# A change to a kernel

A Trainium2 kernel in Tile for eight cores. Each change is traced through the code before it is run; then its result is given, and at the end why.

## The inputs

From the reference program:

~~~python
D_MODEL = 1024
BATCH = 1
SEQ = 256
DEPTH = 1
N_HEADS = 16
HEAD_DIM = 64
ATTN_W = N_HEADS * HEAD_DIM
Q_BLOCK = 128
LRU_W = D_MODEL
N_LRU_BLOCKS = 16
LRU_BLOCK = LRU_W // N_LRU_BLOCKS
CONV_W = 4
LRU_C = 8.0
N_BRANCHES = 2
IN_COLS = 3 * ATTN_W + N_HEADS + 2 * LRU_W + N_BRANCHES * D_MODEL
SPLITS = (ATTN_W, 2 * ATTN_W, 3 * ATTN_W, 3 * ATTN_W + N_HEADS,
          3 * ATTN_W + N_HEADS + LRU_W, 3 * ATTN_W + N_HEADS + 2 * LRU_W)
N_EXPERTS = 32
TOP_K = 4
D_EXPERT = D_MODEL
SWIGLU_ALPHA = 1.702
SWIGLU_LIMIT = 7.0
EXPERT_BLOCK = 256
RMS_EPS = 1e-6
kernel_name = "hybrid_fox_rglru_moe_block"
_drawn_inputs = setup_float32
def setup_float32(seed: int = 0) -> dict:
    key = jax.random.key(0)
    ks = jax.random.split(key, 24)
    L, D, E, I = DEPTH, D_MODEL, N_EXPERTS, D_EXPERT
    nrm = lambda k, shape, s: jax.random.normal(k, shape, jnp.float32) * s
    u = jax.random.uniform(ks[9], (L, LRU_W), jnp.float32, 0.9, 0.999)
    p = u ** (1.0 / LRU_C)
    return {
        "x": nrm(ks[0], (BATCH, SEQ, D), 1.0),
        "norm1_scale": 1.0 + nrm(ks[1], (L, D), 0.02),
        "w_in": nrm(ks[2], (L, D, IN_COLS), D ** -0.5),
        "f_bias": 2.0 + nrm(ks[3], (L, N_HEADS), 0.5),
        "gate_bias": nrm(ks[4], (L, N_BRANCHES * D), 0.02),
        "conv_w": nrm(ks[5], (L, CONV_W, LRU_W), CONV_W ** -0.5),
        "conv_b": nrm(ks[6], (L, LRU_W), 0.02),
        "rg_wa": nrm(ks[7], (L, N_LRU_BLOCKS, LRU_BLOCK, LRU_BLOCK), LRU_BLOCK ** -0.5),
        "rg_ba": nrm(ks[8], (L, N_LRU_BLOCKS, LRU_BLOCK), 0.02),
        "rg_wx": nrm(ks[10], (L, N_LRU_BLOCKS, LRU_BLOCK, LRU_BLOCK), LRU_BLOCK ** -0.5),
        "rg_bx": nrm(ks[11], (L, N_LRU_BLOCKS, LRU_BLOCK), 0.02),
        "rg_lambda": jnp.log(p / (1.0 - p)),
        "w_attn_proj": nrm(ks[12], (L, ATTN_W, D), ATTN_W ** -0.5),
        "w_rec_proj": nrm(ks[13], (L, LRU_W, D), LRU_W ** -0.5),
        "w_out": nrm(ks[14], (L, D, D), D ** -0.5),
        "norm2_scale": 1.0 + nrm(ks[15], (L, D), 0.02),
        "router_w": nrm(ks[16], (L, D, E), D ** -0.5),
        "router_b": nrm(ks[17], (L, E), 0.01),
        "moe_w1": nrm(ks[18], (L, E, D, 2 * I), D ** -0.5),
        "moe_b1": nrm(ks[19], (L, E, 2 * I), 0.02),
        "moe_w2": nrm(ks[20], (L, E, I, D), I ** -0.5),
        "moe_b2": nrm(ks[21], (L, E, D), 0.02),
        "final_norm_scale": 1.0 + nrm(ks[22], (D,), 0.02),
    }
def setup_float32(seed=0):
    import zlib
    import numpy as np
    out = dict(_drawn_inputs(seed))
    spreads = {}
    factors = {'gate_bias': 10.237,
     'rg_ba': 15.421,
     'rg_bx': 10.443,
     'moe_b1': 5.281,
     'moe_b2': 6.088,
     'final_norm_scale': 22.706}
    for name, (base, spread) in spreads.items():
        noise = np.random.default_rng([zlib.crc32(name.encode()), seed]).standard_normal(out[name].shape)
        drawn = base * np.exp(spread * noise) if base else spread * noise
        out[name] = __import__('jax').numpy.asarray(drawn.astype(out[name].dtype))
    for name, factor in factors.items():
        out[name] = (out[name] * factor).astype(out[name].dtype)
    return out
def setup_inputs():
    return {k: jnp.asarray(v).astype(jnp.bfloat16) for k, v in setup_float32(0).items()}
~~~

## The kernel

This version passes the check below.

~~~python
import numpy as np
import concourse.bass as bass
import concourse.tile as tile
from concourse import mybir
from concourse.kernels.custom_comms.mesh import (
    tile_mesh_allgather_device,
    tile_mesh_reducescatter_device,
)
ACT = mybir.ActivationFunctionType
ALU = mybir.AluOpType
AX = mybir.AxisListType
BF = mybir.dt.bfloat16
F32 = mybir.dt.float32
CORES = ("core_a", "core_b", "hbm")
G8 = [list(range(8))]
CAP = 64
NW = 26
QD = 3
EPS = 1e-6
def input_shard_spec():
    return {
        "f_bias": (None, CORES),
        "conv_w": (None, None, CORES),
        "conv_b": (None, CORES),
        "rg_wa": (None, CORES, None, None),
        "rg_ba": (None, CORES, None),
        "rg_wx": (None, CORES, None, None),
        "rg_bx": (None, CORES, None),
        "rg_lambda": (None, CORES),
        "w_attn_proj": (None, None, CORES),
        "w_rec_proj": (None, None, CORES),
        "w_out": (None, None, CORES),
        "router_w": (None, CORES, None),
        "moe_w1": (None, CORES, None, None),
        "moe_b1": (None, CORES, None),
        "moe_w2": (None, CORES, None, None),
        "moe_b2": (None, CORES, None),
    }
def _after(tc, ins, earlier):
    tc.add_manual_dep(ins.ins, earlier.ins.name,
                      mybir.DependencyInfo(mybir.DependencyClass.Sync, mybir.DependencyReason.DATA))
def kernel(tc, ins, outs):
    nc = tc.nc
    mm = nc.tensor.matmul
    act = nc.scalar.activation
    V = nc.vector
    G = nc.gpsimd
    ET = mybir.EngineType
    pid = nc.sync.partition_id()
    pid_v = nc.vector.partition_id()
    LNEXP = "natural_log_exp_and_others"
    with (
        tc.sbuf_pool(name="wpool", bufs=NW) as wpool,
        tc.sbuf_pool(name="cpool", bufs=1) as cp,
        tc.sbuf_pool(name="bpool", bufs=1) as bp,
    ):
        mixer = tc.sbuf_pool(name="mixer", bufs=1)
        sp = mixer.__enter__()
        nc.scalar.preload_act_table_set(LNEXP)
        ms = tc.manual_schedule(engines={ET.PE, ET.Activation, ET.DVE, ET.SP})
        ms.__enter__()
        x_ap = ins["x"][0]
        xt = sp.tile([128, 2, 1024], BF, name="xt", tag="t4a")
        for m in range(2):
            nc.sync.dma_start(out=xt[:, m, :], in_=x_ap[m * 128:m * 128 + 128, :])
        win_ap = ins["w_in"][0].rearrange("(c p) n -> p c n", p=128)
        win = {}
        def load_win(nm, off):
            t = sp.tile([128, 8, 128], BF, name=f"win_{nm}")
            nc.sync.dma_start(out=t[:], in_=win_ap[:, :, bass.ds(pid * 128 + off, 128)])
            win[nm] = t
        load_win("xr", 3088)
        wf = sp.tile([128, 8, 2], BF, name="wf")
        nc.sync.dma_start(out=wf[:], in_=win_ap[:, :, bass.ds(pid * 2 + 3072, 2)])
        load_win("q", 0)
        load_win("k", 1024)
        load_win("v", 2048)
        load_win("yr", 4112)
        pr2 = cp.tile([32, 128], BF, name="pr2")
        V.memset(pr2[:], 0.0)
        gb_ap = ins["gate_bias"][0].rearrange("(g c) -> g c", g=2)
        nc.sync.dma_start(out=pr2[8:10, :], in_=gb_ap[:, bass.ds(pid * 128, 128)])
        nc.sync.dma_start(out=pr2[10:11, :], in_=ins["norm2_scale"][:, bass.ds(pid * 128, 128)])
        load_win("ga", 5136)
        load_win("gr", 6160)
        wproj = {}
        for nm in ("w_attn_proj", "w_rec_proj", "w_out"):
            t = bp.tile([128, 8, 128], BF, name=nm)
            nc.sync.dma_start(out=t[:], in_=ins[nm][0].rearrange("(p c) n -> p c n", c=8))
            wproj[nm] = t
        xo = bp.tile([128, 2, 128], BF, name="xo")
        nc.sync.dma_start(
            out=xo[:], in_=x_ap.rearrange("(p m) d -> p m d", m=2)[:, :, bass.ds(pid * 128, 128)])
        pr1 = cp.tile([32, 128], BF, name="pr1")
        G.memset(pr1[:], 0.0)
        sm = nc.scalar.dma_start
        row = lambda ap: ap.rearrange("(o p) -> o p", o=1)
        sm(out=pr1[0:8, :], in_=ins["norm1_scale"][0].rearrange("(c p) -> c p", p=128))
        sm(out=pr1[15:16, :], in_=ins["rg_lambda"][:])
        sm(out=pr1[16:17, 0:2], in_=ins["f_bias"][:])
        sm(out=pr1[8:12, :], in_=ins["conv_w"][0])
        sm(out=pr1[12:13, :], in_=ins["conv_b"][:])
        sm(out=pr1[13:14, :], in_=row(ins["rg_ba"][0].rearrange("b j -> (b j)")))
        sm(out=pr1[14:15, :], in_=row(ins["rg_bx"][0].rearrange("b j -> (b j)")))
        wab = cp.tile([128, 2, 64], BF, name="wab")
        sm(out=wab[:, 0, :], in_=ins["rg_wa"][0].rearrange("b i j -> (b i) j"))
        sm(out=wab[:, 1, :], in_=ins["rg_wx"][0].rearrange("b i j -> (b i) j"))
        sm(out=pr2[0:8, :], in_=ins["norm2_scale"][0].rearrange("(c p) -> c p", p=128))
        rw = cp.tile([128, 32], BF, name="rw")
        sm(out=rw[:], in_=ins["router_w"][0])
        rb = cp.tile([1, 32], BF, name="rb")
        sm(out=rb[:], in_=ins["router_b"][:])
        fs4 = cp.tile([4, 256], BF, name="fs4")
        sm(out=fs4[:], in_=ins["final_norm_scale"][:].rearrange("(q c) -> q c", q=4))
        b12 = cp.tile([128, 3072], BF, name="b12")
        sm(out=b12[0:128:32, 0:2048], in_=ins["moe_b1"][0])
        sm(out=b12[0:128:32, 2048:3072], in_=ins["moe_b2"][0])
        ones_t = cp.tile([128, 128], BF, name="ones_t")
        ones = ones_t[:]
        V.memset(ones, 1.0)
        onesf = sp.tile([2, 256], F32, name="onesf")
        V.memset(onesf[:], 1.0)
        nch = sp.tile([128, 256], BF, name="nch")
        V.memset(nch[:], 0.0)
        eps = cp.tile([128, 2], F32, name="eps")
        V.memset(eps[:, 0:1], EPS)
        V.memset(eps[:, 1:2], 1.0 + 1.2e-7)
        def ctile(nm, shape, dt=BF, fill=0.0):
            t = cp.tile(shape, dt, name=nm)
            G.memset(t[:], fill)
            return t
        def pick(ap, op, fill, base, pattern, cm):
            G.affine_select(out=ap, in_=ap, compare_op=op, fill=fill, base=base,
                            pattern=pattern, channel_multiplier=cm)
        ident = ctile("ident", [128, 128])[:]
        pick(ident, ALU.not_equal, 1.0, 0, [[-1, 128]], 1)
        cmask = ctile("cmask", [128, 128])[:]
        pick(cmask, ALU.is_ge, -1e30, 0, [[-1, 128]], 1)
        sel = ctile("sel", [128, 2, 128])
        for h in range(2):
            for q in range(2):
                pick(sel[:, h, :], ALU.not_equal, 1.0, -(h + 32 * q), [[0, 128]], 1)
        identf = ctile("identf", [128, 128], F32)
        pick(identf[:], ALU.not_equal, 1.0, 0, [[-1, 128]], 1)
        utri = ctile("utri", [128, 128], BF, 1.0)[:]
        pick(utri, ALU.is_gt, 0.0, 0, [[1, 128]], -1)
        iot_t = cp.tile([128, CAP], BF, name="iot")
        G.iota(iot_t[:], pattern=[[1, CAP]], base=-256, channel_multiplier=0,
               allow_small_or_imprecise_dtypes=True)
        iot = iot_t[:]
        ident8 = ctile("ident8", [128, 128])[:]
        pick(ident8, ALU.not_equal, 0.125, 0, [[-1, 128]], 1)
        b4f = ctile("b4f", [128, 32, 4], F32, 1.0)
        pick(b4f[:], ALU.is_ge, 0.0, 0, [[-4, 32], [0, 4]], 1)
        pick(b4f[:], ALU.is_ge, 0.0, 3, [[4, 32], [0, 4]], -1)
        b4f = b4f[:].rearrange("p a b -> p (a b)")
        hot4 = ctile("hot4", [4, 32, 4])
        pick(hot4[:], ALU.not_equal, 1.0, 0, [[0, 32], [1, 4]], -1)
        hot4 = hot4[:].rearrange("p a b -> p (a b)")
        mhalf = cp.tile([128, 2], F32, name="mhalf")
        G.memset(mhalf[:], -0.5)
        w1t, w2t = {}, {}
        wq = []
        def wload(out, in_):
            d = nc.sync.dma_start(out=out, in_=in_)
            if len(wq) >= QD:
                _after(tc, d, wq[-QD])
            wq.append(d)
        def load_expert_tile(i):
            e, c = divmod(i, 12)
            if c < 8:
                t = wpool.tile([128, 2048], BF, name=f"w1_{e}_{c}", tag="w")
                wload(t[:], ins["moe_w1"][0, e, c * 128:c * 128 + 128, :])
                w1t[e, c] = t
            else:
                cb = c - 8
                t = wpool.tile([128, 8, 256], BF, name=f"w2_{e}_{cb}", tag="w")
                wload(t[:], ins["moe_w2"][0, e].rearrange("(k p) n -> p k n", p=128)
                      [:, :, cb * 256:cb * 256 + 256])
                w2t[e, cb] = t
        for i in range(NW):
            load_expert_tile(i)
        with tc.psum_pool(name="ps1", bufs=8) as ps:
            bank = lambda nm, shape, dt=F32: ps.tile(shape, dt, name=nm, tag="b")
            pt1 = bank("pt1", [128, 32], BF)
            nc.tensor.transpose(pt1[:], pr1[:], ident[0:32, 0:32])
            pf = cp.tile([128, 32], F32, name="pf")
            V.tensor_copy(pf[:], pt1[:])
            pb = pf
            nfb = cp.tile([2, 1], F32, name="nfb")
            V.tensor_scalar(nfb[:], pf[0:2, 16:17], -1.0, None, ALU.mult)
            lt = cp.tile([128, 4], F32, name="lt")
            lam = pf[:, 15:16]
            act(lt[:, 0:1], lam, ACT.Abs)
            act(lt[:, 1:2], lt[:, 0:1], ACT.Exp, scale=-1.0)
            act(lt[:, 1:2], lt[:, 1:2], ACT.Ln, bias=1.0)
            V.tensor_scalar(lt[:, 2:3], lam, -1.0, 0.0, ALU.mult, ALU.max)
            V.tensor_tensor(lt[:, 1:2], lt[:, 1:2], lt[:, 2:3], ALU.add)
            sp8 = cp.tile([128, 2], F32, name="sp8")
            V.tensor_scalar(sp8[:, 0:1], lt[:, 1:2], -8.0, None, ALU.mult)
            V.tensor_scalar(sp8[:, 1:2], lt[:, 1:2], -16.0, None, ALU.mult)
            dw = cp.tile([128, 4, 128], BF, name="dw")
            for j in range(4):
                G.tensor_scalar(dw[:, j, :], ident, pf[:, 8 + j:9 + j], None, ALU.mult)
            st = sp.tile([128, 4], F32, name="st")
            sq = sp.tile([128, 1024], BF, name="sq", tag="s2a")
            act(sq[:], xt[:, 0, :], ACT.Square, accum_out=st[:, 0:1])
            sq2 = sp.tile([128, 1024], BF, name="sq2", tag="s2b")
            V.scalar_tensor_tensor(sq2[:], xt[:, 1, :], 1.0, xt[:, 1, :], ALU.mult, ALU.mult,
                                   accum_out=st[:, 1:2])
            act(st[:, 2:4], st[:, 0:2], ACT.Ln, scale=1.0 / 1024, bias=eps[:, 0:1])
            act(st[:, 2:4], st[:, 2:4], ACT.Exp, scale=-0.5)
            xs = sp.tile([128, 2, 1024], BF, name="xs")
            for m in range(2):
                V.tensor_scalar(xs[:, m, :], xt[:, m, :], st[:, 2 + m:3 + m], None, ALU.mult)
            xnT = sp.tile([128, 8, 256], BF, name="xnT")
            tps = [bank(f"tp{cg}", [128, 4, 256], BF) for cg in range(2)]
            for c in range(8):
                for m in range(2):
                    nc.tensor.transpose(tps[c // 4][:, c % 4, m * 128:m * 128 + 128],
                                        xs[:, m, c * 128:c * 128 + 128], ident)
            V.tensor_tensor(xnT[:, 0:4, :], tps[0][:],
                            pf[:, 0:4].unsqueeze(2).to_broadcast([128, 4, 256]), ALU.mult)
            for c in range(4, 8):
                act(xnT[:, c, :], tps[1][:, c - 4, :], ACT.Copy, scale=pf[:, c:c + 1])
            def projT(nm, w, n):
                p = bank(f"p_{nm}", [n, 256])
                for c in range(8):
                    mm(p[:], w[:, c, :], xnT[:, c, :], start=c == 0, stop=c == 7)
                return p
            fl = lambda nm, shape=(128, 256): sp.tile(list(shape), F32, name=nm)
            pxr = projT("xr", win["xr"], 128)
            xp = sp.tile([128, 259], BF, name="xp")
            V.memset(xp[:, 0:3], 0.0)
            V.tensor_copy(xp[:, 3:259], pxr[:])
            pfg = projT("f", wf, 2)
            pu = bank("pu", [128, 256])
            for j in range(4):
                mm(pu[:], dw[:, j, :], xp[:, j:j + 256], start=j == 0, stop=j == 3)
            z = sp.tile([2, 4, 256], F32, name="z", tag="t4a")
            act(z[:, 1, :], pfg[:], ACT.Abs, bias=pf[0:2, 16:17])
            act(z[:, 1, :], z[:, 1, :], ACT.Exp, scale=-1.0)
            act(z[:, 1, :], z[:, 1, :], ACT.Ln, bias=1.0)
            V.tensor_scalar(z[:, 2, :], pfg[:], -1.0, nfb[:], ALU.mult, ALU.add)
            u = sp.tile([128, 256], BF, name="u")
            V.tensor_scalar(u[:], pu[:], pf[:, 12:13], None, ALU.add)
            qT = sp.tile([128, 256], BF, name="qT")
            kT = sp.tile([128, 256], BF, name="kT")
            pq = projT("q", win["q"], 128)
            pri = bank("pri", [128, 2, 256])
            for g2 in range(2):
                for b in range(2):
                    bs = slice(b * 64, b * 64 + 64)
                    mm(pri[bs, g2, :], wab[bs, g2, :], u[bs, :], start=g2 == 0, stop=g2 == 1)
            act(qT[:], pq[:], ACT.Copy, scale=0.125)
            pk = projT("k", win["k"], 128)
            V.scalar_tensor_tensor(z[:, 1, :], z[:, 2, :], 0.0, z[:, 1, :], ALU.max, ALU.add)
            V.tensor_tensor_scan(z[:, 3, :], onesf[:], z[:, 1, :], 0.0, ALU.mult, ALU.add)
            V.tensor_copy(nch[0:2, :], z[:, 3, :])
            V.tensor_tensor(nch[32:34, :], z[:, 3, :], nch[0:2, :], ALU.subtract)
            zri = fl("zri", (128, 2, 256))
            for g2 in range(2):
                V.tensor_scalar(zri[:, g2, :], pri[:, g2, :], pf[:, 13 + g2:14 + g2], -80.0,
                                ALU.add, ALU.max)
            V.tensor_copy(kT[:], pk[:])
            act(zri[:], zri[:], ACT.Exp, scale=-1.0)
            act(zri[:], zri[:], ACT.Ln, bias=1.0)
            act(zri[:], zri[:], ACT.Exp, scale=-1.0)
            pay1 = bp.tile([128, 2, 256], BF, name="pay1")
            nmx = sp.tile([128, 4], F32, name="nmx")
            rsum = sp.tile([128, 8], F32, name="rsum")
            P = sp.tile([128, 2, 384], BF, name="P", tag="s2a")
            Pn = sp.tile([128, 2, 384], BF, name="Pn", tag="s2b")
            PT = sp.tile([128, 2, 384], BF, name="PT")
            s = [bank(f"s{h}", [128, 384]) for h in range(2)]
            def score(h, m):
                hs = slice(h * 64, h * 64 + 64)
                n = 128 * (m + 1)
                o = s[h][:, m * 128:m * 128 + n]
                mm(o, qT[hs, m * 128:m * 128 + 128], kT[hs, 0:n], start=True, stop=False)
                mm(o, sel[:, h, :], nch[:, 0:n], start=False, stop=False)
                mm(s[h][:, m * 256:m * 256 + 128], ident, cmask, start=False, stop=True)
                return o
            vt = sp.tile([128, 2, 128], BF, name="vt")
            pv = bank("pv", [128, 2, 128])
            av = bank("av", [128, 256])
            for h in range(2):
                for m in range(2):
                    score(h, m)
            for m in range(2):
                for c in range(8):
                    mm(pv[:, m, :], xnT[:, c, m * 128:m * 128 + 128], win["v"][:, c, :],
                       start=c == 0, stop=c == 7)
            a = fl("a")
            a2 = fl("a2")
            act(a2[:], zri[:, 0, :], ACT.Exp, scale=sp8[:, 1:2])
            act(a2[:], a2[:], ACT.Ln, scale=-1.0, bias=eps[:, 1:2])
            act(a2[:], a2[:], ACT.Exp, scale=0.5)
            act(a[:], zri[:, 0, :], ACT.Exp, scale=sp8[:, 0:1])
            bb = fl("bb")
            for i in range(4):
                h, m = divmod(i, 2)
                n = 128 * (m + 1)
                o = s[h][:, m * 128:m * 128 + n]
                V.tensor_reduce(nmx[:, i:i + 1], o, AX.X, ALU.max, negate=True)
                act(P[:, h, m * 128:m * 128 + n], o, ACT.Exp, bias=nmx[:, i:i + 1],
                    accum_out=rsum[:, i:i + 1])
            V.tensor_tensor(bb[:], zri[:, 1, :], u[:], ALU.mult)
            V.tensor_copy(vt[:], pv[:])
            pyr = projT("yr", win["yr"], 128)
            y2 = fl("y2")
            act(y2[:], pyr[:], ACT.Square)
            for h in range(2):
                for m in range(2):
                    i = h * 2 + m
                    n = 128 * (m + 1)
                    V.reciprocal(rsum[:, 4 + i:5 + i], rsum[:, i:i + 1])
                    V.tensor_scalar(Pn[:, h, m * 128:m * 128 + n], P[:, h, m * 128:m * 128 + n],
                                    rsum[:, 4 + i:5 + i], None, ALU.mult)
            pts = []
            for h in range(2):
                pt = bank(f"pt{h}", [128, 384], BF)
                for j in range(3):
                    nc.tensor.transpose(pt[:, j * 128:j * 128 + 128], Pn[:, h, j * 128:j * 128 + 128], ident)
                pts.append(pt)
            V.memset(a2[:, 0:1], 1.0)
            V.tensor_tensor(bb[:], bb[:], a2[:], ALU.mult)
            for h in range(2):
                V.tensor_copy(PT[:, h, :], pts[h][:])
            for h in range(2):
                hs = slice(h * 64, h * 64 + 64)
                mm(av[hs, :], vt[:, 0, hs], PT[:, h, 0:256], start=True, stop=False)
                mm(av[hs, 128:256], vt[:, 1, hs], PT[:, h, 256:384], start=False, stop=True)
            V.tensor_scalar(y2[:], y2[:], 0.044715, 1.0, ALU.mult, ALU.add)
            V.tensor_tensor(y2[:], y2[:], pyr[:], ALU.mult)
            V.tensor_scalar(y2[:], y2[:], -50.0, None, ALU.max)
            act(y2[:], y2[:], ACT.Exp, scale=-2 * 0.7978845608028654)
            act(y2[:], y2[:], ACT.Ln, bias=1.0)
            act(y2[:], y2[:], ACT.Exp, scale=-1.0)
            h_ = fl("h_")
            V.tensor_tensor_scan(h_[:], a[:], bb[:], 0.0, ALU.mult, ALU.add)
            V.tensor_copy(pay1[:, 0, :], av[:])
            ag1 = [bp.tile([128, 8, 256], BF, name=f"ag1{i}") for i in range(2)]
            tile_mesh_allgather_device(tc, ag1[0][:], pay1[:, 0, :], "R (a b) f -> S (R a) b f",
                                       {"b": 8}, replica_groups=G8)
            V.tensor_tensor(y2[:], y2[:], pyr[:], ALU.mult)
            V.tensor_tensor(pay1[:, 1, :], h_[:], y2[:], ALU.mult)
            tile_mesh_allgather_device(tc, ag1[1][:], pay1[:, 1, :], "R (a b) f -> S (R a) b f",
                                       {"b": 8}, replica_groups=G8)
            pt2 = bank("pt2", [128, 32], BF)
            nc.tensor.transpose(pt2[:], pr2[:], ident[0:32, 0:32])
            pg = cp.tile([128, 32], F32, name="pg")
            V.tensor_copy(pg[:], pt2[:])
            gt2 = bp.tile([128, 2, 256], F32, name="gt2")
            for i, nm in enumerate(("ga", "gr")):
                pgg = projT(nm, win[nm], 128)
                V.tensor_scalar(gt2[:, i, :], pgg[:], pg[:, 8 + i:9 + i], -80.0, ALU.add, ALU.max)
            act(gt2[:], gt2[:], ACT.Exp, scale=-1.0)
            act(gt2[:], gt2[:], ACT.Ln, bias=1.0)
            act(gt2[:], gt2[:], ACT.Exp, scale=-1.0)
            fsp = bank("fsp", [128, 256])
            mm(fsp[:], hot4, fs4[:], start=True, stop=True)
            fsc = cp.tile([128, 256], F32, name="fsc")
            V.tensor_copy(fsc[:], fsp[:])
            rbp = bank("rbp", [128, 32])
            mm(rbp[:], ones[0:1, :], rb[:], start=True, stop=True)
            rbb = cp.tile([128, 32], F32, name="rbb")
            V.tensor_copy(rbb[:], rbp[:])
            twos = cp.tile([128, 64], BF, name="twos")
            V.memset(twos[:], 2.0)
            pa = bank("pa", [128, 256])
            prr = bank("prr", [128, 256])
            for r in range(8):
                mm(pa[:], wproj["w_attn_proj"][:, r, :], ag1[0][:, r, :], start=r == 0, stop=r == 7)
            for r in range(8):
                mm(prr[:], wproj["w_rec_proj"][:, r, :], ag1[1][:, r, :], start=r == 0, stop=r == 7)
            mg = bp.tile([128, 256], BF, name="mg")
            V.tensor_tensor(gt2[:, 0, :], gt2[:, 0, :], pa[:], ALU.mult)
            V.tensor_tensor(gt2[:, 1, :], gt2[:, 1, :], prr[:], ALU.mult)
            V.tensor_tensor(mg[:], gt2[:, 0, :], gt2[:, 1, :], ALU.add)
            mixer.__exit__(None, None, None)
            post = tc.sbuf_pool(name="post", bufs=1, reuse_waits="tile")
            sp = post.__enter__()
            ag2 = bp.tile([128, 8, 256], BF, name="ag2")
            tile_mesh_allgather_device(tc, ag2[:], mg[:], "R (a b) f -> S (R a) b f",
                                       {"b": 8}, replica_groups=G8)
            px = bank("px", [128, 2, 128])
            for m in range(2):
                for r in range(8):
                    mm(px[:, m, :], ag2[:, r, m::2], wproj["w_out"][:, r, :],
                       start=r == 0, stop=r == 7)
            x1 = bp.tile([128, 2, 128], F32, name="x1")
            V.tensor_tensor(x1[:], px[:], xo[:], ALU.add)
            pxT = bank("pxT", [128, 2, 128])
            for m in range(2):
                nc.tensor.transpose(pxT[:, m, :], x1[:, m, :], identf[:])
            pay3 = sp.tile([128, 194], F32, name="pay3")
            act(pay3[:, 0:128].bitcast(BF).rearrange("p (m d) -> p m d", m=2), x1[:], ACT.Copy)
            lp = pay3[:, 128:194].rearrange("p (m k) -> p m k", m=2)
            xh = sp.tile([128, 2, 2, 128], BF, name="xh")
            xsc = sp.tile([128, 2, 128], F32, name="xsc")
            act(xh[:, 0], pxT[:], ACT.Copy, scale=pg[:, 10:11])
            V.tensor_scalar(xsc[:], pxT[:], pg[:, 10:11], None, ALU.mult)
            V.tensor_tensor(xh[:, 1], xsc[:], xh[:, 0], ALU.subtract)
            plg = bank("plg", [128, 2, 32])
            for m in range(2):
                for k in range(2):
                    mm(plg[:, m, :], xh[:, k, m, :], rw[:], start=k == 0, stop=k == 1)
            sqj = sp.tile([128, 2, 128], F32, name="sqj")
            for m in range(2):
                act(sqj[:, m, :], x1[:, m, :], ACT.Square, accum_out=lp[:, m, 32:33])
            V.tensor_copy(lp[:, :, 0:32], plg[:])
            ag3 = sp.tile([128, 8, 194], F32, name="ag3")
            ag3x = ag3[:, :, 0:128].bitcast(BF)
            tile_mesh_allgather_device(tc, ag3[:], pay3[:], "R p f -> S p R f", replica_groups=G8)
            ag3l = ag3[:, :, 128:194].rearrange("p r (m k) -> p m k r", m=2)
            ls = sp.tile([128, 2, 33], F32, name="ls")
            V.tensor_reduce(ls[:, :, 32:33], ag3l[:, :, 32:33, :], AX.X, ALU.add)
            rs2 = sp.tile([128, 2], F32, name="rs2")
            act(rs2[:].unsqueeze(2), ls[:, :, 32:33], ACT.Ln, scale=1.0 / 1024, bias=eps[:, 0:1])
            act(rs2[:], rs2[:], ACT.Exp, scale=-0.5)
            V.tensor_reduce(ls[:, :, 0:32], ag3l[:, :, 0:32, :], AX.X, ALU.add)
            xn2 = sp.tile([128, 2, 1024], BF, name="xn2")
            lg = sp.tile([128, 2, 32], F32, name="lg")
            mx = sp.tile([128, 2, 8], F32, name="mx")
            nmx2 = sp.tile([128, 2], F32, name="nmx2")
            ee = sp.tile([128, 2, 32], F32, name="ee")
            gs = sp.tile([128, 4], F32, name="gs")
            mk4 = sp.tile([128, 2, 4], BF, name="mk4")
            g4 = sp.tile([128, 2, 4], F32, name="g4")
            me = [bass.ds(pid_v * 4, 4)]
            for m in range(2):
                act(xn2[:, m, :].rearrange("p (r d) -> p r d", r=8),
                    ag3x[:, :, m * 128:m * 128 + 128], ACT.Copy, scale=rs2[:, m:m + 1])
            for m in range(2):
                V.scalar_tensor_tensor(lg[:, m, :], ls[:, m, 0:32], rs2[:, m:m + 1], rbb[:],
                                       ALU.mult, ALU.add)
                V.max(mx[:, m, :], lg[:, m, :])
                V.tensor_scalar(mk4[:, m, :], lg[:, m, me[0]], mx[:, m, 3:4], None, ALU.is_ge)
            pp = bank("pp", [128, 2, 4])
            mm(pp[:, 0, :], utri, mk4[:, 0, :], start=True, stop=True)
            mm(pp[:, 1, :], utri, mk4[:, 1, :], start=True, stop=False)
            mm(pp[:, 1, :], ones, mk4[:, 0, :], start=False, stop=True)
            V.tensor_scalar(nmx2[:].unsqueeze(2), mx[:, :, 0:1], -1.0, None, ALU.mult)
            for m in range(2):
                act(ee[:, m, :], lg[:, m, :], ACT.Exp, bias=nmx2[:, m:m + 1])
            nc.scalar.preload_act_table_set("exp_and_others")
            vv = sp.tile([128, 2, 4], BF, name="vv")
            V.scalar_tensor_tensor(vv[:], mk4[:], -256.0, pp[:], ALU.mult, ALU.add)
            S = sp.tile([128, 2, 4, CAP], BF, name="S")
            SG = sp.tile([128, 2, 4, 2, CAP], BF, name="SG")
            for m in range(2):
                V.tensor_tensor(S[:, m], iot.unsqueeze(1).to_broadcast([128, 4, CAP]),
                                vv[:, m, :].unsqueeze(2).to_broadcast([128, 4, CAP]), ALU.is_equal)
            xeT = sp.tile([128, 8, 4 * CAP], BF, name="xeT")
            xgs = [bank(f"xg{cg}", [128, 2, 256]) for cg in range(4)]
            for cg in range(4):
                for c2 in range(2):
                    c = cg * 2 + c2
                    for m in range(2):
                        mm(xgs[cg][:, c2, :], xn2[:, m, c * 128:c * 128 + 128],
                           S[:, m].rearrange("p e j -> p (e j)"), start=m == 0, stop=m == 1)
                if cg % 2 == 0:
                    V.tensor_tensor(xeT[:, cg * 2:cg * 2 + 2, :], xgs[cg][:],
                                    pg[:, cg * 2:cg * 2 + 2].unsqueeze(2).to_broadcast([128, 2, 256]),
                                    ALU.mult)
                else:
                    for c2 in range(2):
                        c = cg * 2 + c2
                        act(xeT[:, c, :], xgs[cg][:, c2, :], ACT.Copy, scale=pg[:, c:c + 1])
            mask = sp.tile([128, 2, 32], F32, name="mask")
            for m in range(2):
                V.tensor_scalar(mask[:, m, :], lg[:, m, :], mx[:, m, 3:4], None, ALU.is_ge)
                V.scalar_tensor_tensor(ee[:, m, :], ee[:, m, :], 1.0, mask[:, m, :], ALU.mult, ALU.mult,
                                       accum_out=gs[:, m:m + 1])
            V.reciprocal(gs[:, 2:4], gs[:, 0:2])
            V.tensor_scalar(gs[:, 2:4], gs[:, 2:4], 0.5, None, ALU.mult)
            for m in range(2):
                V.tensor_scalar(g4[:, m, :], ee[:, m, me[0]], gs[:, 2 + m:3 + m], None, ALU.mult)
            for m in range(2):
                for d in range(2):
                    V.tensor_tensor(SG[:, m, :, d, :], S[:, m],
                                    g4[:, m, :].unsqueeze(2).to_broadcast([128, 4, CAP]), ALU.mult)
            GT = sp.tile([128, 2, 4, 128], BF, name="GT")
            for m in range(2):
                gt = bank(f"gt{m}", [128, 4, 128], BF)
                for e in range(4):
                    nc.tensor.transpose(gt[:, e, :], SG[:, m, e].rearrange("p d j -> p (d j)"), ident)
                V.tensor_copy(GT[:, m], gt[:])
        ms.__exit__(None, None, None)
        for i in range(NW, 48):
            load_expert_tile(i)
        accb = sp.tile([128, 2, 4, 2, 128], BF, name="accb")
        with (
            tc.psum_pool(name="psh", bufs=1) as psh,
            tc.psum_pool(name="psy", bufs=2) as psy,
            tc.psum_pool(name="psa", bufs=1) as psa,
            tc.sbuf_pool(name="hp", bufs=2) as hp,
        ):
            acc = {}
            for hf in range(2):
                for m in range(2):
                    t = psa.tile([128, 4, 128], F32, name=f"acc{hf}{m}")
                    mm(t[:], ident8, ag3x[:, hf::2, m * 128:m * 128 + 128], start=True, stop=False)
                    acc[hf, m] = t
            for e in range(4):
                es = slice(32 * e, 32 * e + 1)
                hg = psh.tile([128, 8, CAP], F32, name="hg")
                hl = psh.tile([128, 8, CAP], F32, name="hl")
                for n in range(16):
                    o = (hg if n < 8 else hl)[:, n % 8, :]
                    mm(o, b12[es, n * 128:n * 128 + 128], ones[es, 0:CAP], start=n % 8 == 0, stop=False)
                for c in range(8):
                    for n in range(16):
                        o = (hg if n < 8 else hl)[:, n % 8, :]
                        mm(o, w1t[e, c][:, n * 128:n * 128 + 128], xeT[:, c, e * CAP:(e + 1) * CAP],
                           start=False, stop=c == 7 and n % 8 == 7)
                g = hp.tile([128, 8, CAP], BF, name="g")
                t = hp.tile([128, 8, CAP], BF, name="t")
                l = hp.tile([128, 8, CAP], BF, name="l")
                ac = hp.tile([128, 8, CAP], BF, name="ac")
                V.tensor_scalar(g[:], hg[:], 7.0, None, ALU.min)
                act(t[:], g[:], ACT.Tanh, scale=0.851)
                V.tensor_scalar(l[:], hl[:], 7.0, -7.0, ALU.min, ALU.max)
                V.scalar_tensor_tensor(g[:], t[:], 1.0, g[:], ALU.add, ALU.mult)
                V.scalar_tensor_tensor(ac[:], l[:], 1.0, g[:], ALU.add, ALU.mult)
                ys = hp.tile([128, 4, 128], BF, name="ys")
                for cb in range(4):
                    y = psy.tile([128, 128], F32, name="y")
                    for hf in range(2):
                        mm(y[hf * 64:hf * 64 + 64, :], twos[es, :],
                           b12[es, 2048 + cb * 256 + hf * 128:2176 + cb * 256 + hf * 128],
                           start=True, stop=False)
                    for k in range(8):
                        for hf in range(2):
                            mm(y[hf * 64:hf * 64 + 64, :], ac[:, k, :],
                               w2t[e, cb][:, k, hf * 128:hf * 128 + 128], start=False, stop=k == 7)
                    V.tensor_copy(ys[:, cb, :], y[:])
                    for hf in range(2):
                        for m in range(2):
                            hs = slice(hf * 64, hf * 64 + 64)
                            mm(acc[hf, m][:, cb, :], GT[hs, m, e, :], ys[hs, cb, :],
                               start=False, stop=e == 3 and cb == 3)
            for m in range(2):
                V.tensor_copy(accb[:, m, :, 0, :], acc[0, m][:])
                act(accb[:, m, :, 1, :], acc[1, m][:], ACT.Copy)
            res = sp.tile([128, 256], BF, name="res")
            tile_mesh_reducescatter_device(
                tc, res[:], accb[:].rearrange("p m q h c -> p (m q h c)"),
                "R (S p) (j c) -> S (p j) c", {"p": 16, "j": 8},
                replica_groups=G8)
            fs = sp.tile([128, 4], F32, name="fst")
            fsq = sp.tile([128, 256], BF, name="fsq")
            act(fsq[:], res[:], ACT.Square, accum_out=fs[:, 0:1])
            pn = psy.tile([128, 1], F32, name="y")
            mm(pn[:], b4f, fs[:, 0:1], start=True, stop=True)
            V.tensor_scalar(fs[:, 1:2], pn[:], 1.0 / 1024, EPS, ALU.mult, ALU.add)
            nc.gpsimd.tensor_tensor(fs[:, 1:2], fs[:, 1:2], mhalf[:, 0:1], ALU.pow)
            fo = sp.tile([128, 256], BF, name="fo")
            V.scalar_tensor_tensor(fo[:], res[:], fs[:, 1:2], fsc[:], ALU.mult, ALU.mult)
            agf = sp.tile([128, 8, 256], BF, name="agf")
            tile_mesh_allgather_device(tc, agf[:], fo[:], "R p f -> S p R f", replica_groups=G8)
            nc.sync.dma_start(
                out=outs[0][:].rearrange("b (s t) (q c) -> (b t q) s c", s=8, q=4), in_=agf[:])
        post.__exit__(None, None, None)
~~~

## The check

Each version is built for the chip and then run in the instruction-level simulator with its race detector on. The run must end, and the outputs must be finite and agree with the reference within bounds. A version can fail by a data race, a semaphore race, a deadlock, NaN or inf, wrong values, a read of memory that it has not written, or a refusal by the build. The simulator fills memory that was never written with NaN and refuses most reads of bytes that still belong to an earlier tile. Tile gives a tile its slot at its first write; tiles of one tag take their slots in the order in which the code first writes them, while other ready work may be reordered; a deadlock over slots is found when the kernel is built.

## Change 1, to the kernel above

~~~diff
--- before.py
+++ after.py
@@ -4,7 +4,7 @@
 from concourse import mybir
 from concourse.kernels.custom_comms.mesh import (
     tile_mesh_allgather_device,
-    tile_mesh_reducescatter_device,
+    tile_mesh_alltoall_device,
 )
 ACT = mybir.ActivationFunctionType
 ALU = mybir.AluOpType
@@ -14,7 +14,7 @@
 CORES = ("core_a", "core_b", "hbm")
 G8 = [list(range(8))]
 CAP = 64
-NW = 26
+NW = 25
 QD = 3
 EPS = 1e-6
 def input_shard_spec():
@@ -56,7 +56,6 @@
     ):
         mixer = tc.sbuf_pool(name="mixer", bufs=1)
         sp = mixer.__enter__()
-        nc.scalar.preload_act_table_set(LNEXP)
         ms = tc.manual_schedule(engines={ET.PE, ET.Activation, ET.DVE, ET.SP})
         ms.__enter__()
         x_ap = ins["x"][0]
@@ -76,8 +75,10 @@
         load_win("k", 1024)
         load_win("v", 2048)
         load_win("yr", 4112)
+        pr1 = cp.tile([32, 128], BF, name="pr1")
         pr2 = cp.tile([32, 128], BF, name="pr2")
-        V.memset(pr2[:], 0.0)
+        G.memset(pr1[:], 0.0)
+        G.memset(pr2[:], 0.0)
         gb_ap = ins["gate_bias"][0].rearrange("(g c) -> g c", g=2)
         nc.sync.dma_start(out=pr2[8:10, :], in_=gb_ap[:, bass.ds(pid * 128, 128)])
         nc.sync.dma_start(out=pr2[10:11, :], in_=ins["norm2_scale"][:, bass.ds(pid * 128, 128)])
@@ -91,8 +92,6 @@
         xo = bp.tile([128, 2, 128], BF, name="xo")
         nc.sync.dma_start(
             out=xo[:], in_=x_ap.rearrange("(p m) d -> p m d", m=2)[:, :, bass.ds(pid * 128, 128)])
-        pr1 = cp.tile([32, 128], BF, name="pr1")
-        G.memset(pr1[:], 0.0)
         sm = nc.scalar.dma_start
         row = lambda ap: ap.rearrange("(o p) -> o p", o=1)
         sm(out=pr1[0:8, :], in_=ins["norm1_scale"][0].rearrange("(c p) -> c p", p=128))
@@ -102,19 +101,12 @@
         sm(out=pr1[12:13, :], in_=ins["conv_b"][:])
         sm(out=pr1[13:14, :], in_=row(ins["rg_ba"][0].rearrange("b j -> (b j)")))
         sm(out=pr1[14:15, :], in_=row(ins["rg_bx"][0].rearrange("b j -> (b j)")))
+        nc.scalar.preload_act_table_set(LNEXP)
         wab = cp.tile([128, 2, 64], BF, name="wab")
-        sm(out=wab[:, 0, :], in_=ins["rg_wa"][0].rearrange("b i j -> (b i) j"))
-        sm(out=wab[:, 1, :], in_=ins["rg_wx"][0].rearrange("b i j -> (b i) j"))
-        sm(out=pr2[0:8, :], in_=ins["norm2_scale"][0].rearrange("(c p) -> c p", p=128))
         rw = cp.tile([128, 32], BF, name="rw")
-        sm(out=rw[:], in_=ins["router_w"][0])
         rb = cp.tile([1, 32], BF, name="rb")
-        sm(out=rb[:], in_=ins["router_b"][:])
         fs4 = cp.tile([4, 256], BF, name="fs4")
-        sm(out=fs4[:], in_=ins["final_norm_scale"][:].rearrange("(q c) -> q c", q=4))
         b12 = cp.tile([128, 3072], BF, name="b12")
-        sm(out=b12[0:128:32, 0:2048], in_=ins["moe_b1"][0])
-        sm(out=b12[0:128:32, 2048:3072], in_=ins["moe_b2"][0])
         ones_t = cp.tile([128, 128], BF, name="ones_t")
         ones = ones_t[:]
         V.memset(ones, 1.0)
@@ -140,6 +132,10 @@
         for h in range(2):
             for q in range(2):
                 pick(sel[:, h, :], ALU.not_equal, 1.0, -(h + 32 * q), [[0, 128]], 1)
+        lg_ = G.dma_start
+        lg_(out=wab[:, 0, :], in_=ins["rg_wa"][0].rearrange("b i j -> (b i) j"))
+        lg_(out=wab[:, 1, :], in_=ins["rg_wx"][0].rearrange("b i j -> (b i) j"))
+        lg_(out=pr2[0:8, :], in_=ins["norm2_scale"][0].rearrange("(c p) -> c p", p=128))
         identf = ctile("identf", [128, 128], F32)
         pick(identf[:], ALU.not_equal, 1.0, 0, [[-1, 128]], 1)
         utri = ctile("utri", [128, 128], BF, 1.0)[:]
@@ -157,8 +153,19 @@
         hot4 = ctile("hot4", [4, 32, 4])
         pick(hot4[:], ALU.not_equal, 1.0, 0, [[0, 32], [1, 4]], -1)
         hot4 = hot4[:].rearrange("p a b -> p (a b)")
+        s16 = ctile("s16", [128, 16])
+        for r in range(8):
+            pick(s16[:], ALU.not_equal, 1.0, -16 * r, [[-1, 16]], 1)
+        wide = ctile("wide", [128, 8 * 129])
+        G.tensor_copy(wide[:].rearrange("p (g x) -> p g x", x=129)[:, :, 0:128:8],
+                      s16[:].unsqueeze(1).to_broadcast([128, 8, 16]))
         mhalf = cp.tile([128, 2], F32, name="mhalf")
         G.memset(mhalf[:], -0.5)
+        lg_(out=rw[:], in_=ins["router_w"][0])
+        lg_(out=rb[:], in_=ins["router_b"][:])
+        lg_(out=fs4[:], in_=ins["final_norm_scale"][:].rearrange("(q c) -> q c", q=4))
+        lg_(out=b12[0:128:32, 0:2048], in_=ins["moe_b1"][0])
+        lg_(out=b12[0:128:32, 2048:3072], in_=ins["moe_b2"][0])
         w1t, w2t = {}, {}
         wq = []
         def wload(out, in_):
@@ -182,11 +189,32 @@
             load_expert_tile(i)
         with tc.psum_pool(name="ps1", bufs=8) as ps:
             bank = lambda nm, shape, dt=F32: ps.tile(shape, dt, name=nm, tag="b")
+            st = sp.tile([128, 4], F32, name="st")
+            sq = sp.tile([128, 1024], BF, name="sq", tag="s2a")
+            act(sq[:], xt[:, 0, :], ACT.Square, accum_out=st[:, 0:1])
+            sq2 = sp.tile([128, 1024], BF, name="sq2", tag="s2b")
+            V.scalar_tensor_tensor(sq2[:], xt[:, 1, :], 1.0, xt[:, 1, :], ALU.mult, ALU.mult,
+                                   accum_out=st[:, 1:2])
+            act(st[:, 2:4], st[:, 0:2], ACT.Ln, scale=1.0 / 1024, bias=eps[:, 0:1])
+            act(st[:, 2:4], st[:, 2:4], ACT.Exp, scale=-0.5)
             pt1 = bank("pt1", [128, 32], BF)
             nc.tensor.transpose(pt1[:], pr1[:], ident[0:32, 0:32])
             pf = cp.tile([128, 32], F32, name="pf")
             V.tensor_copy(pf[:], pt1[:])
             pb = pf
+            xs = sp.tile([128, 2, 1024], BF, name="xs")
+            for m in range(2):
+                V.tensor_scalar(xs[:, m, :], xt[:, m, :], st[:, 2 + m:3 + m], None, ALU.mult)
+            xnT = sp.tile([128, 8, 256], BF, name="xnT")
+            tps = [bank(f"tp{cg}", [128, 4, 256], BF) for cg in range(2)]
+            for c in range(8):
+                for m in range(2):
+                    nc.tensor.transpose(tps[c // 4][:, c % 4, m * 128:m * 128 + 128],
+                                        xs[:, m, c * 128:c * 128 + 128], ident)
+            V.tensor_tensor(xnT[:, 0:4, :], tps[0][:],
+                            pf[:, 0:4].unsqueeze(2).to_broadcast([128, 4, 256]), ALU.mult)
+            for c in range(4, 8):
+                act(xnT[:, c, :], tps[1][:, c - 4, :], ACT.Copy, scale=pf[:, c:c + 1])
             nfb = cp.tile([2, 1], F32, name="nfb")
             V.tensor_scalar(nfb[:], pf[0:2, 16:17], -1.0, None, ALU.mult)
             lt = cp.tile([128, 4], F32, name="lt")
@@ -202,27 +230,6 @@
             dw = cp.tile([128, 4, 128], BF, name="dw")
             for j in range(4):
                 G.tensor_scalar(dw[:, j, :], ident, pf[:, 8 + j:9 + j], None, ALU.mult)
-            st = sp.tile([128, 4], F32, name="st")
-            sq = sp.tile([128, 1024], BF, name="sq", tag="s2a")
-            act(sq[:], xt[:, 0, :], ACT.Square, accum_out=st[:, 0:1])
-            sq2 = sp.tile([128, 1024], BF, name="sq2", tag="s2b")
-            V.scalar_tensor_tensor(sq2[:], xt[:, 1, :], 1.0, xt[:, 1, :], ALU.mult, ALU.mult,
-                                   accum_out=st[:, 1:2])
-            act(st[:, 2:4], st[:, 0:2], ACT.Ln, scale=1.0 / 1024, bias=eps[:, 0:1])
-            act(st[:, 2:4], st[:, 2:4], ACT.Exp, scale=-0.5)
-            xs = sp.tile([128, 2, 1024], BF, name="xs")
-            for m in range(2):
-                V.tensor_scalar(xs[:, m, :], xt[:, m, :], st[:, 2 + m:3 + m], None, ALU.mult)
-            xnT = sp.tile([128, 8, 256], BF, name="xnT")
-            tps = [bank(f"tp{cg}", [128, 4, 256], BF) for cg in range(2)]
-            for c in range(8):
-                for m in range(2):
-                    nc.tensor.transpose(tps[c // 4][:, c % 4, m * 128:m * 128 + 128],
-                                        xs[:, m, c * 128:c * 128 + 128], ident)
-            V.tensor_tensor(xnT[:, 0:4, :], tps[0][:],
-                            pf[:, 0:4].unsqueeze(2).to_broadcast([128, 4, 256]), ALU.mult)
-            for c in range(4, 8):
-                act(xnT[:, c, :], tps[1][:, c - 4, :], ACT.Copy, scale=pf[:, c:c + 1])
             def projT(nm, w, n):
                 p = bank(f"p_{nm}", [n, 256])
                 for c in range(8):
@@ -342,11 +349,11 @@
             V.tensor_copy(pay1[:, 0, :], av[:])
             ag1 = [bp.tile([128, 8, 256], BF, name=f"ag1{i}") for i in range(2)]
             tile_mesh_allgather_device(tc, ag1[0][:], pay1[:, 0, :], "R (a b) f -> S (R a) b f",
-                                       {"b": 8}, replica_groups=G8)
+                                       {"b": 8}, replica_groups=G8, stream="ag10")
             V.tensor_tensor(y2[:], y2[:], pyr[:], ALU.mult)
             V.tensor_tensor(pay1[:, 1, :], h_[:], y2[:], ALU.mult)
             tile_mesh_allgather_device(tc, ag1[1][:], pay1[:, 1, :], "R (a b) f -> S (R a) b f",
-                                       {"b": 8}, replica_groups=G8)
+                                       {"b": 8}, replica_groups=G8, stream="ag11")
             pt2 = bank("pt2", [128, 32], BF)
             nc.tensor.transpose(pt2[:], pr2[:], ident[0:32, 0:32])
             pg = cp.tile([128, 32], F32, name="pg")
@@ -383,7 +390,7 @@
             sp = post.__enter__()
             ag2 = bp.tile([128, 8, 256], BF, name="ag2")
             tile_mesh_allgather_device(tc, ag2[:], mg[:], "R (a b) f -> S (R a) b f",
-                                       {"b": 8}, replica_groups=G8)
+                                       {"b": 8}, replica_groups=G8, stream="ag2")
             px = bank("px", [128, 2, 128])
             for m in range(2):
                 for r in range(8):
@@ -410,9 +417,9 @@
             for m in range(2):
                 act(sqj[:, m, :], x1[:, m, :], ACT.Square, accum_out=lp[:, m, 32:33])
             V.tensor_copy(lp[:, :, 0:32], plg[:])
-            ag3 = sp.tile([128, 8, 194], F32, name="ag3")
+            ag3 = bp.tile([128, 8, 194], F32, name="ag3")
             ag3x = ag3[:, :, 0:128].bitcast(BF)
-            tile_mesh_allgather_device(tc, ag3[:], pay3[:], "R p f -> S p R f", replica_groups=G8)
+            tile_mesh_allgather_device(tc, ag3[:], pay3[:], "R p f -> S p R f", replica_groups=G8, stream="ag3")
             ag3l = ag3[:, :, 128:194].rearrange("p r (m k) -> p m k r", m=2)
             ls = sp.tile([128, 2, 33], F32, name="ls")
             V.tensor_reduce(ls[:, :, 32:33], ag3l[:, :, 32:33, :], AX.X, ALU.add)
@@ -490,19 +497,22 @@
         ms.__exit__(None, None, None)
         for i in range(NW, 48):
             load_expert_tile(i)
-        accb = sp.tile([128, 2, 4, 2, 128], BF, name="accb")
+        accb = bp.tile([128, 4, 2, 256], BF, name="accb")
+        rcv = bp.tile([128, 4, 2, 256], BF, name="rcv")
+        agf = bp.tile([128, 8, 256], BF, name="agf")
         with (
             tc.psum_pool(name="psh", bufs=1) as psh,
             tc.psum_pool(name="psy", bufs=2) as psy,
             tc.psum_pool(name="psa", bufs=1) as psa,
             tc.sbuf_pool(name="hp", bufs=2) as hp,
         ):
-            acc = {}
-            for hf in range(2):
+            acc = []
+            for cb in range(4):
+                t = psa.tile([128, 2, 256], F32, name=f"acc{cb}")
                 for m in range(2):
-                    t = psa.tile([128, 4, 128], F32, name=f"acc{hf}{m}")
-                    mm(t[:], ident8, ag3x[:, hf::2, m * 128:m * 128 + 128], start=True, stop=False)
-                    acc[hf, m] = t
+                    mm(t[:, m, :], ident8, ag3x[:, 2 * cb:2 * cb + 2, m * 128:m * 128 + 128],
+                       start=m == 0, stop=False)
+                acc.append(t)
             for e in range(4):
                 es = slice(32 * e, 32 * e + 1)
                 hg = psh.tile([128, 8, CAP], F32, name="hg")
@@ -525,6 +535,19 @@
                 V.scalar_tensor_tensor(g[:], t[:], 1.0, g[:], ALU.add, ALU.mult)
                 V.scalar_tensor_tensor(ac[:], l[:], 1.0, g[:], ALU.add, ALU.mult)
                 ys = hp.tile([128, 4, 128], BF, name="ys")
+                def combine(e, cb, ys):
+                    for hf in range(2):
+                        for m in range(2):
+                            hs = slice(hf * 64, hf * 64 + 64)
+                            mm(acc[cb][:, m, hf * 128:hf * 128 + 128], GT[hs, m, e, :], ys[hs, cb, :],
+                               start=False, stop=e == 3 and hf == 1 and m == 1)
+                    if e < 3:
+                        return
+                    V.tensor_copy(accb[:, cb, 0, :], acc[cb][:, 0, :])
+                    act(accb[:, cb, 1, :], acc[cb][:, 1, :], ACT.Copy)
+                    tile_mesh_alltoall_device(tc, rcv[:, cb], accb[:, cb],
+                                              "R (S p) m c -> S (R p) m c", {"p": 16},
+                                              replica_groups=G8, stream=f"a2a{cb}")
                 for cb in range(4):
                     y = psy.tile([128, 128], F32, name="y")
                     for hf in range(2):
@@ -536,19 +559,15 @@
                             mm(y[hf * 64:hf * 64 + 64, :], ac[:, k, :],
                                w2t[e, cb][:, k, hf * 128:hf * 128 + 128], start=False, stop=k == 7)
                     V.tensor_copy(ys[:, cb, :], y[:])
-                    for hf in range(2):
-                        for m in range(2):
-                            hs = slice(hf * 64, hf * 64 + 64)
-                            mm(acc[hf, m][:, cb, :], GT[hs, m, e, :], ys[hs, cb, :],
-                               start=False, stop=e == 3 and cb == 3)
-            for m in range(2):
-                V.tensor_copy(accb[:, m, :, 0, :], acc[0, m][:])
-                act(accb[:, m, :, 1, :], acc[1, m][:], ACT.Copy)
-            res = sp.tile([128, 256], BF, name="res")
-            tile_mesh_reducescatter_device(
-                tc, res[:], accb[:].rearrange("p m q h c -> p (m q h c)"),
-                "R (S p) (j c) -> S (p j) c", {"p": 16, "j": 8},
-                replica_groups=G8)
+                    if cb > 0:
+                        combine(e, cb - 1, ys)
+                combine(e, 3, ys)
+            res = psy.tile([128, 256], F32, name="y")
+            for cb in range(4):
+                for m in range(2):
+                    g = m * 4 + cb
+                    mm(res[:], wide[:, g * 128:g * 128 + 128], rcv[:, cb, m, :],
+                       start=cb == 0 and m == 0, stop=cb == 3 and m == 1)
             fs = sp.tile([128, 4], F32, name="fst")
             fsq = sp.tile([128, 256], BF, name="fsq")
             act(fsq[:], res[:], ACT.Square, accum_out=fs[:, 0:1])
@@ -558,8 +577,7 @@
             nc.gpsimd.tensor_tensor(fs[:, 1:2], fs[:, 1:2], mhalf[:, 0:1], ALU.pow)
             fo = sp.tile([128, 256], BF, name="fo")
             V.scalar_tensor_tensor(fo[:], res[:], fs[:, 1:2], fsc[:], ALU.mult, ALU.mult)
-            agf = sp.tile([128, 8, 256], BF, name="agf")
-            tile_mesh_allgather_device(tc, agf[:], fo[:], "R p f -> S p R f", replica_groups=G8)
+            tile_mesh_allgather_device(tc, agf[:], fo[:], "R p f -> S p R f", replica_groups=G8, stream="agf")
             nc.sync.dma_start(
                 out=outs[0][:].rearrange("b (s t) (q c) -> (b t q) s c", s=8, q=4), in_=agf[:])
         post.__exit__(None, None, None)
~~~

### Trace

1. The hunks in order.
 - Import: all-to-all replaces reduce-scatter. NW goes from 26 to 25.
 - The table preload moves behind the first `sm` loads; `pr1`/`pr2` are both cleared on GpSimd.
 - `wab`, `pr2[0:8]`, `rw`, `rb`, `fs4`, `b12` now load through `lg_ = G.dma_start`.
 - New constants `s16` [128,16] and `wide` [128,1032].
 - The RMS/transposition block moves ahead of the `nfb`/`lt`/`dw` block (tags s2a, s2b, b).
 - `stream=` names are given to the gathers; `ag3` moves to `bp`.
 - `accb`, `rcv`, `agf` are in `bp`. `acc` is four banks keyed by `cb` instead of (hf, m).
 - `combine` is deferred by one `cb`, with four all-to-alls at e=3.
 - `res` becomes a PSUM tile of tag y, summed by eight matmuls.

2. Early constants. `G.memset(pr2[:], 0.0)` comes before `pr2[8:10]` and `pr2[10:11]` on SP and `pr2[0:8]` on GpSimd. These rows are disjoint, and the memset is an ordinary tile write ordered before each DMA. The reader is the `pt2` transpose, later in the text. `wab` is first read by `pri`, `rw` by `plg`, `rb` by `rbp`, `fs4` by `fsp`, `b12` by `hg`; all are written under the same names first. No cast is involved, and a plain DMA from GpSimd is legal. Closed.

3. The moved block. `sq` reads `xt` and `eps`, and both are written above. `xnT` needs `pf[:, 0:8]`; `V.tensor_copy(pf[:], pt1[:])` stands before it. The first writes for tag b are still pt1, tp0, tp1, p_xr. Tag s2a is still sq then P, s2b is sq2 then Pn, and t4a is xt then z. The order is unchanged, so no slot cycle appears. The preload still precedes the first `act`.

4. Is `wide` right? `s16` gets 1 where p - 16r - j = 0, that is p mod 16 = j. The copy puts s16[:, k] at column 129g + 8k, k = 0..15. Window g starts at 128g, so relative columns are g + 8k: g=0 gives 0..120, g=3 gives 3..123, g=7 gives 7..127. Group g-1 ends at relative g - 9, which is negative for g up to 7; group g+1 starts at 129 + g. The window is clean, and the last column is 7·128+127 = 1023, below 1032. Copy shapes are [128,8,16] on both sides. Closed.

5. Does `res` match the old scatter? The all-to-all sends partition (S p) to S at (R p), so p mod 16 is the token row and the matmul sums over R. Output partition is 8k + g with g = 4m + cb. The old pattern was (p j) with j = (m q), which is the same. The 256 columns are (h c) in both. `start` is only on cb=0, m=0, and `stop` only on cb=3, m=1. The eight matmuls all use K=128, so they form one ordinary group. The loop rebinds `g`, but no later line uses the old tile.

6. Space. PSUM: hg and hl 2 banks, y 2, acc 4 of exactly 2 KiB, total 8. Tag y holds `res` (1 KiB) and `pn`, both live, in two slots. SBUF per partition before padding: wpool 25·4096 = 102400; cp about 15.5 KB including wide 2064; bp 6144+512+1024+8192+2048+512+4096+1024+6208+12288 = 42048; mixer about 43.6 KB. The sum is about 203.5 KB against about 212,800 bytes, more than 5 KiB free. The later phase, post plus hp, is no larger than mixer. Closed.

7. Seeding of `acc`. For each cb, m=0 has start=True and clears the written-bits of the whole bank; m=1 has start=False and lands on clear bits in columns 256..511, so it overwrites. The PSUM page of the Trainium skill allows this idiom for disjoint columns. The values are `ag3x[:, 2cb:2cb+2, ...]`, r = 2cb + hf at columns hf·128, matching the old `hf::2`. The output is [128,256] and the moving operand [128,2,128], equal at 256 elements; whether the builder wants equal ranks is not in the printed lines.

8. `combine`, by trips. e=0: cb=0 no call; cb=1 calls combine(0,0); then combine(0,1), combine(0,2), and the tail combine(0,3). `ys[:, cb, :]` is copied before each. At e=3 each call copies `acc[cb]` after its last matmul. The V and ACT reads share one bank, but Tile orders two engines on one bank within a tensor. `rcv[:, cb]` is read only by the `res` matmuls. The semaphores of `stream=f"a2a{cb}"` are inside the library and not printed.

9. Which PE row tiles write one bank inside `combine`? The line is `mm(acc[cb][:, m, hf * 128:hf * 128 + 128], GT[hs, m, e, :], ys[hs, cb, :], ...)` with `hs = slice(hf * 64, hf * 64 + 64)`. For e=0, cb=0:
 - hf=0, m=0: rows 0..63, bank acc0, columns 0..127, all 128 output partitions.
 - hf=0, m=1: rows 0..63, bank acc0, columns 256..383.
 - hf=1, m=0: rows 64..127, bank acc0, columns 128..255, all 128 partitions.
 - hf=1, m=1: rows 64..127, bank acc0, columns 384..511.
 The second and third are adjacent on TensorE, use disjoint row groups, and write the same bank in all four quadrants. Could queue order protect them? The TensorE page states that matmuls of different row groups run concurrently, starting about 4 ns apart, and that completion in program order still holds. Completion order does not stop both from writing the bank in one cycle.

10. Is that a fault? The PSUM page says two TensorE writes from different row tiles of one tiling mode into one bank and quadrant raise PSUM_COLLISION, or silently give wrong sums at 1-2 columns; here each writes 128 columns. Software must order them, and Tile gives two TensorE instructions queue order only. No line in `combine` adds a dependency between hf=0 and hf=1.

11. Did the previous layout have this? It wrote `acc[hf, m][:, cb, :]`, so hf=0 used banks acc00/acc01 and hf=1 used acc10/acc11: each row tile had its own banks. Other half-row matmuls: `s[h]` has a bank per head. `pri[bs, g2, :]` uses row halves with output partitions `bs`, hence different quadrants. `hg` and `y` biases use one row tile per e, followed by K=128 matmuls that cover those rows. Within one e, only the new `acc[cb]` puts two disjoint row tiles on the same bank and quadrants. The hf=0 to hf=1 step inside each call is not separated.

12. Weighing. Arithmetic, layout, space and slot order close. The all-to-all streams and the rank of the seeding operand rest on unprinted code and are only possible risks. The PSUM bank conflict in `combine` follows from the printed lines at the first call, e=0 cb=0, and recurs in all sixteen calls. The forecast is that the race check reports two unordered TensorE writes to one bank; the remaining doubt is whether the simulator sees row-tile overlap.

Verdict before the run: it fails with a data race (chance of passing: 23 in 100).

### Result

The version failed with a data race.

~~~text
concourse.bass_interp.WorkerRaceCondition: Worker process crashed during simulation: 1 (exit code 1), 2 (exit code 1), 3 (exit code 1), 4 (exit code 1), 5 (exit code 1), 6 (exit code 1), 7 (exit code 1), 8 (exit code 1)
Worker 1 raised bass_rust.PsumBankConflict: PSUM bank conflict (core 0): PE WRITE(acc0_819) and the earlier PE WRITE(acc0_819) both use PSUM bank 4, partitions 0-31, and nothing orders them: the earlier instruction is PE instruction #856 and engine PE is only synchronized with PE instructions through #820. PSUM collision: two Tensor Engine matmuls from different row tiles (stationary operands at SBUF partitions 0 and 64, tiling mode 64x128) write the same PSUM bank quadrant (partitions 0-127 and 0-127) without ordering. The PE array runs different row tiles of one tiling mode concurrently; on  [cut]
Prior Instruction I-1028 :  PE Matmult out=[dt.float32@acc0_819_set+256:[[512, 128], [1, 128]]] in=[dt.bfloat16@ys_986_set:[[512, 64], [1, 128]], dt.bfloat16@GT_743_set+512:[[1024, 64], [1, 128]]] start_tensor_calc=False stop_tensor_calc=False tile_size=(64, 128) tile_position=(0, 0) ldweights=False  layer=timed_kernel
Current Instruction I-1029 :  PE Matmult out=[dt.float32@acc0_819_set+128:[[512, 128], [1, 128]]] in=[dt.bfloat16@ys_986_set+32768:[[512, 64], [1, 128]], dt.bfloat16@GT_743_set+65536:[[1024, 64], [1, 128]]] start_tensor_calc=False stop_tensor_calc=False tile_size=(64, 128) tile_position=(64, 0) ldweights=False  layer=timed_kernel
Prior Instruction Traceback:
File "kernel.py", line 563, in kernel
combine(e, cb - 1, ys)
File "kernel.py", line 542, in combine
mm(acc[cb][:, m, hf * 128:hf * 128 + 128], GT[hs, m, e, :], ys[hs, cb, :],
~~~

## Trying a fix

Steps 9 and 10 found it. I-1028 is hf=0, m=1 (`acc0` offset 256, row tile 0); I-1029 is hf=1, m=0 (offset 128, row tile 64); both write bank 4. Full-height matmuls over a zero-padded `ys` leave one row tile and keep `acc[cb]` whole.

~~~diff
--- before.py
+++ after.py
@@ -535,11 +535,10 @@
                 V.scalar_tensor_tensor(g[:], t[:], 1.0, g[:], ALU.add, ALU.mult)
                 V.scalar_tensor_tensor(ac[:], l[:], 1.0, g[:], ALU.add, ALU.mult)
-                ys = hp.tile([128, 4, 128], BF, name="ys")
+                ys = hp.tile([128, 4, 256], BF, name="ys")
+                V.memset(ys[:], 0.0)
                 def combine(e, cb, ys):
-                    for hf in range(2):
-                        for m in range(2):
-                            hs = slice(hf * 64, hf * 64 + 64)
-                            mm(acc[cb][:, m, hf * 128:hf * 128 + 128], GT[hs, m, e, :], ys[hs, cb, :],
-                               start=False, stop=e == 3 and hf == 1 and m == 1)
+                    for m in range(2):
+                        mm(acc[cb][:, m, :], GT[:, m, e, :], ys[:, cb, :],
+                           start=False, stop=e == 3 and m == 1)
                     if e < 3:
                         return
@@ -559,5 +558,7 @@
                             mm(y[hf * 64:hf * 64 + 64, :], ac[:, k, :],
                                w2t[e, cb][:, k, hf * 128:hf * 128 + 128], start=False, stop=k == 7)
-                    V.tensor_copy(ys[:, cb, :], y[:])
+                    for hf in range(2):
+                        hs = slice(hf * 64, hf * 64 + 64)
+                        V.tensor_copy(ys[hs, cb, hf * 128:hf * 128 + 128], y[hs, :])
                     if cb > 0:
                         combine(e, cb - 1, ys)
~~~

Each `combine` matmul now spans all 128 rows, so no two row tiles meet in `acc[cb]`. Rows 0..63 feed only columns 0..127, rows 64..127 only columns 128..255; the rest adds zero, so the sums hold. `ys` grows to 2 KiB in each of two slots, 2 KiB more in all, inside space that mixer freed. What remains is the unprinted code of the four all-to-alls, which the simulator may not have reached before this fault. Chance of passing: 71 in 100.

The patched version passed the check.

The pass confirms the cure: every matmul into `acc[cb]` now spans 128 rows, so the collision is removed, not hidden. It also shows the four all-to-alls passing the check; the patched version was not run on a chip. The per-`cb` sends stay. The price is products with zero, a memset per expert and a second copy per `cb`.

## Why change 1 failed

By the Trainium skill's PSUM page, two TensorE writes from different row tiles of one tiling mode into one bank and quadrant must be ordered, and Tile gives them queue order only. Before the change, `acc[hf, m]` gave each row tile two banks of its own.

The fault is one of the chip, not only of the check: the PSUM page reports error 1004 for such pairs at 4 or more fp32 columns, and here each writes 128. This kernel on a chip: not run.

The trace in hindsight. The forecast was right, and steps 9 to 11 decided it. The result settles the doubt of step 12 about whether the simulator sees row-tile overlap, and the build accepted the operand ranks doubted in step 7.

Step 3 says that `sq` reads `eps`; the printed call for `sq` reads only `xt`, and the `Ln` activation on `st` reads `eps`, which changes nothing in the order. Step 6's "cp about 15.5 KB" and "mixer about 43.6 KB" agree with the tile sizes, and the build accepted the space, also with the larger `ys` of the patched version. Step 8 left the all-to-all semaphores open as library code. The first run stopped too early to settle them; the patched version ran through all four all-to-alls and passed.

To carry over. When a change regroups PSUM accumulators, list for each bank the start partitions of the stationary operands that write it; slices in different row tiles of one tiling mode, here at 0 and 64, that write a common quadrant of it need separate banks, an ordering between them, or one row tile, as with one full-height matmul in their place.
